# A change to a kernel

A Trainium2 kernel in Tile. Each change is traced through the code before it is run; then its result is given, and at the end why.

## The inputs

From the reference program:

~~~python
D_MODEL = 2048
BATCH = 1
SEQ = 256
DEPTH = 2
HEAD_DIM = 128
CHUNK = 128
QB = 128
N_A_GROUPS = 8
A_WIDTH = N_A_GROUPS * HEAD_DIM
N_B_HEADS = 8
DILATED_CONFIGS = ((128, 1), (512, 4), (2048, 16))
N_B_GROUPS = len(DILATED_CONFIGS)
B_WIDTH = N_B_HEADS * HEAD_DIM
MIX_WIDTH = A_WIDTH + B_WIDTH
IN_WIDTH = 2 * A_WIDTH + N_B_GROUPS * B_WIDTH + 2 * B_WIDTH
D_FF = -(-8 * D_MODEL // (3 * 256)) * 256
ROPE_THETA = 10000.0
EPS = 1e-6
kernel_name = "hybrid_gmlp_dilated_attn_block"
_drawn_inputs = setup_inputs
def setup_inputs(seed: int = 0) -> dict:
    key = jax.random.key(seed)
    ks = jax.random.split(key, 17)
    f32 = jnp.float32
    nrm = lambda k, shape, scale: jax.random.normal(k, shape, f32) * scale
    gain = lambda k, shape: 1.0 + 0.02 * jax.random.normal(k, shape, f32)
    return {
        "x": jax.random.normal(ks[0], (BATCH, SEQ, D_MODEL), f32),
        "mix_norm": gain(ks[1], (DEPTH, D_MODEL)),
        "w_in": nrm(ks[2], (DEPTH, D_MODEL, IN_WIDTH), D_MODEL ** -0.5),
        "a_ln_g": gain(ks[3], (DEPTH, N_A_GROUPS, HEAD_DIM)),
        "a_ln_b": nrm(ks[4], (DEPTH, N_A_GROUPS, HEAD_DIM), 0.02),
        "a_w_s": nrm(ks[5], (DEPTH, N_A_GROUPS, CHUNK, CHUNK), CHUNK ** -0.5),
        "a_b_s": gain(ks[6], (DEPTH, N_A_GROUPS, CHUNK)),
        "q_norm": gain(ks[7], (DEPTH, HEAD_DIM)),
        "k_norm": gain(ks[8], (DEPTH, HEAD_DIM)),
        "a_out_norm": gain(ks[9], (DEPTH, A_WIDTH)),
        "b_out_norm": gain(ks[10], (DEPTH, B_WIDTH)),
        "w_out": nrm(ks[11], (DEPTH, MIX_WIDTH, D_MODEL), MIX_WIDTH ** -0.5),
        "ffn_norm": gain(ks[12], (DEPTH, D_MODEL)),
        "w_gate": nrm(ks[13], (DEPTH, D_MODEL, D_FF), D_MODEL ** -0.5),
        "w_up": nrm(ks[14], (DEPTH, D_MODEL, D_FF), D_MODEL ** -0.5),
        "w_down": nrm(ks[15], (DEPTH, D_FF, D_MODEL), D_FF ** -0.5),
    }
def setup_inputs(seed=0):
    import zlib
    import numpy as np
    out = dict(_drawn_inputs(seed))
    spreads = {}
    factors = {'a_ln_g': 7.763,
     'a_ln_b': 7.719,
     'a_b_s': 4.954,
     'q_norm': 5.402,
     'k_norm': 5.722,
     'a_out_norm': 3.857,
     'b_out_norm': 3.748,
     'ffn_norm': 3.88}
    for name, (base, spread) in spreads.items():
        noise = np.random.default_rng([zlib.crc32(name.encode()), seed]).standard_normal(out[name].shape)
        drawn = base * np.exp(spread * noise) if base else spread * noise
        out[name] = __import__('jax').numpy.asarray(drawn.astype(out[name].dtype))
    for name, factor in factors.items():
        out[name] = (out[name] * factor).astype(out[name].dtype)
    return out
~~~

## The kernel

This version passes the check below. Parts that the changes do not touch are left out, as marked.

~~~python
from contextlib import ExitStack
import concourse.bass as bass
import concourse.tile as tile
from concourse import mybir
from concourse._compat import with_exitstack
from concourse.masks import make_identity
F32 = mybir.dt.float32
F32R = mybir.dt.float32r
BF16 = mybir.dt.bfloat16
ACTF = mybir.ActivationFunctionType
ALU = mybir.AluOpType
P = 128
D = 2048
SEQ = 256
NT = SEQ // P
DEPTH = 2
KD = D // P
NG = 8
NH = 8
HH = 4
W = 512
D_FF = 5632
NFF = D_FF // W
KFF = D_FF // P
A_WIDTH = 1024
DIL = ((128, 1), (512, 4), (2048, 16))
NQ = len(DIL)
EPS = 1e-6
BIG = 1e30
KC = 4
HK = 2
S_GU = 4
FORMS = ("11", "22", "S1", "S3", "S2", "12", "S4")
SLOTS = 22
PLAIN_RAW, PLAIN_RING = 3, 4
UNIT_RAW, UNIT_RING = 5, 6
CHUNKS = ((4, 4), (4, 4), (3, 2))
MM_NS = 227
FFN_LIMIT = 30000
H_NS = 4000
MARGIN_NS = 800
BACKLOG_NS = 4000
UNIT_NS = 3000
UNITS = 3
WARM = 9
X_NS = 3000
START_NS = 6000
class Queues:
    def __init__(self):
        self.pe = 0.0
        self.at = {"act": 0.0, "dve": 0.0, "pool": 0.0}
        self.chain = 0.0
    def spend(self, engine, ns):
        start = max(self.at[engine], self.chain, self.pe)
        self.at[engine] = start + ns
        self.chain = start + ns + 90
    def spend_pe(self, ns):
        self.pe = max(self.pe, self.chain) + ns
        self.chain = self.pe + 90
    def backlog(self):
        return max(self.at["act"], self.at["dve"]) - self.pe
class Engine:
    def __init__(self, queues, engine, name, cost):
        self._q, self._e, self._name, self._cost = queues, engine, name, cost
    def __getattr__(self, op):
        f = getattr(self._e, op)
        def call(**kw):
            n = 1
            for d in kw["out"].shape[1:]:
                n *= d
            self._q.spend(self._name, self._cost(op, n, kw))
            return f(**kw)
        return call
def act_cost(op, n, kw):
    return 150 + 0.84 * n + (0 if isinstance(kw.get("scale", 1.0), float) else 90)
def dve_cost(op, n, kw):
    if op == "bn_stats":
        n = 128
    return 120 + n * (0.52 if op == "tensor_scalar" else 1.05)
def pool_cost(op, n, kw):
    return 1000
class Lease:
    def __init__(self, q, n):
        self.q, self.free = q, [0.0] * n
    def can(self, n):
        return sum(f <= self.q.pe for f in self.free) >= n
    def take(self, n=1):
        if not self.can(n):
            yield lambda: self.can(n)
        self.free.sort()
        del self.free[:n]
    def give(self, n=1):
        self.free += [self.q.chain] * n
class Raw:
    def __init__(self, srcs, cap):
        self.srcs, self.cap, self.tile = srcs, cap, None
class Item:
    def __init__(self, slots, cap, prep, run):
        self.slots, self.cap, self.prep, self.run = slots, cap, prep, run
@with_exitstack
def trunk_kernel(ctx: ExitStack, tc: tile.TileContext, aps: dict):
    nc = tc.nc
    PSUM = bass.MemoryType.PSUM
    q = Queues()
    act = Engine(q, nc.scalar, "act", act_cost)
    dve = Engine(q, nc.vector, "dve", dve_cost)
    pool = Engine(q, nc.gpsimd, "pool", pool_cost)
# ... lines 108 to 113 left out
    const = ctx.enter_context(tc.tile_pool(name="const", bufs=1))
    gen = ctx.enter_context(tc.tile_pool(name="gen", bufs=SLOTS))
    tmp = ctx.enter_context(tc.tile_pool(name="tmp", bufs=2))
    st_p = ctx.enter_context(tc.tile_pool(name="st_p", bufs=32))
    mm_p = ctx.enter_context(tc.tile_pool(name="mm_p", bufs=4, space=PSUM))
    sc_p = ctx.enter_context(tc.tile_pool(name="sc_p", bufs=1, space=PSUM))
    sd_p = ctx.enter_context(tc.tile_pool(name="sd_p", bufs=2, space=PSUM))
    def slot(shape, dtype, name):
        return gen.tile(list(shape), dtype, tag="g", name=name)
    def t2(name, shape=(P, W), dtype=F32):
        return tmp.tile(list(shape), dtype, tag="t2", name=name)
    def stat(name, shape):
        return st_p.tile(list(shape), F32, tag="st", name=name)
    def side(name, shape=(P, 2, SEQ)):
        return sd_p.tile(list(shape), F32, tag="sd", name=name)
    ident = const.tile([P, P], F32, name="ident")
    mhalf = const.tile([P, 16], F32, name="mhalf")
    junk = const.tile([P, W], BF16, name="junk")
    masks = const.tile([P, NQ, P + SEQ], BF16, name="masks")
    mixg = const.tile([P, DEPTH, KD], F32, name="mixg")
    ffng = const.tile([P, DEPTH, KD], F32, name="ffng")
    aog = const.tile([P, DEPTH, NG], F32, name="aog")
    bog = const.tile([P, DEPTH, NH], F32, name="bog")
    bs = const.tile([P, DEPTH, NG], F32, name="bs")
    xs = [const.tile([P, D], F32, name=f"xs{t}") for t in range(NT)]
    def rsqrt(out, in_, scale, n):
        flat = 1
        for d in n:
            flat *= d
        s = stat("rsq", [P, *n])
        e = mhalf[:, :flat]
        if len(n) == 2:
            e = e.rearrange("p (a b) -> p a b", a=n[0])
        dve.tensor_scalar(out=s, in0=in_, scalar1=scale, scalar2=EPS, op0=ALU.mult, op1=ALU.add)
        pool.tensor_tensor(out=out, in0=s, in1=e, op=ALU.pow)
    def pause(ns):
        q.chain = max(q.chain, q.pe) + ns
        yield
    class Job:
        def __init__(self, steps, limit):
            self.steps = steps
            self.limit = limit
            self.t = q.pe
            self.when = None
        def step(self):
            saved, q.chain = q.chain, self.t
            try:
                self.when = next(self.steps)
            except StopIteration:
                jobs.remove(self)
            self.t, q.chain = q.chain, saved
    jobs = []
    def add(steps, limit=BACKLOG_NS):
        jobs.append(Job(steps, limit))
        jobs.sort(key=lambda job: -job.limit)
    def run_jobs(extra=0):
        for job in list(jobs):
            if job.t + MARGIN_NS <= q.pe and (job.when is None or job.when()):
                if q.backlog() <= job.limit + extra:
                    job.step()
    def drain(ready):
        stuck = 0
        while not ready():
            assert stuck < 2000, "operand is never made"
            stuck += 1
            q.pe += 100
            run_jobs(1000)
    def split_scaled(hi, lo, src, g):
        act.activation(out=hi, in_=src, func=ACTF.Copy, scale=g)
        dve.scalar_tensor_tensor(
            out=lo, in0=src, scalar=g, in1=hi.bitcast(F32), op0=ALU.mult, op1=ALU.subtract)
    def transpose_pair(src_of, c0, name):
        tp = side(name)
        for i in range(2):
            for t in range(NT):
                q.spend_pe(108)
                nc.tensor.transpose(
                    out=tp[:, i, t * P:(t + 1) * P], in_=src_of(t)[:, (c0 + i) * P:(c0 + i + 1) * P],
                    identity=ident)
        return tp
    def quad_T(src_of, put, g_of, name, free=lambda: None):
        yield from sd_lease.take(2)
        both = slot([P, 2, 4, SEQ], F32R, name)
        hi, lo = both[:, 0], both[:, 1]
        tps = [transpose_pair(src_of, 2 * pr, name + "p") for pr in range(2)]
        free()
        yield
        for pr in range(2):
            tp = tps[pr]
            if g_of is None:
                sl = slice(2 * pr, 2 * pr + 2)
                act.activation(out=hi[:, sl, :], in_=tp, func=ACTF.Copy)
                dve.tensor_tensor(
                    out=lo[:, sl, :], in0=tp, in1=hi[:, sl, :].bitcast(F32), op=ALU.subtract)
            else:
                for i in range(2):
                    k = 2 * pr + i
                    split_scaled(hi[:, k, :], lo[:, k, :], tp[:, i, :], g_of(k))
            sd_lease.give()
            if pr == 0:
                yield
        put(hi, lo)
    class Layer:
        pass
    layers = [Layer() for _ in range(DEPTH)]
    for l, L in enumerate(layers):
        L.l = l
        L.xT = {}
        L.fT = {}
        L.aT = {}
        L.bT = {}
        L.hT = {}
        L.kv = {}
        L.kvt = {}
        L.tab_ready = False
    def operand(table):
        def get(kt, t):
            drain(lambda: kt // 4 in table)
            hi, lo = table[kt // 4]
            sl = slice(t * P, (t + 1) * P)
            return hi[:, kt % 4, sl], lo[:, kt % 4, sl]
        return get
    def row_scale(ssq, n, width, name):
        r = const.tile([P, NT], F32, name=name)
        s = stat("rs", [P, NT])
        dve.tensor_reduce(out=s, in_=ssq, axis=mybir.AxisListType.X, op=ALU.add)
        rsqrt(r, s, 1.0 / width, (NT,))
        return r
    def layer_consts(L):
        l = L.l
        yield from pause(9000)
        yield from t2_lease.take(2)
        tabs = slot([P, 2, 4 * SEQ], F32, "tab")
        L.tab = tabs[:, 0, :].rearrange("p (a b t d) -> p a b t d", a=2, b=2, t=NT)
        cs = tabs[:, 1, :2 * NT * P].rearrange("p (j t d) -> p j t d", j=2, t=NT)
        nc.sync.dma_start(out=cs, in_=aps["cs"])
        g = [t2("gn", (P, 2, P)) for _ in range(2)]
        for i, nm in enumerate(("k_norm", "q_norm")):
            nc.sync.dma_start(out=g[i], in_=aps[nm][l].partition_broadcast(P))
        yield from pause(6000)
        for i in range(2):
            for j in range(2):
                for t in range(NT):
                    dve.scalar_tensor_tensor(
                        out=L.tab[:, j, i, t, :], in0=cs[:, j, t, :],
                        scalar=1.0 if i == 0 else -(P ** -0.5), in1=g[i][:, j, :],
                        op0=ALU.mult, op1=ALU.mult)
            t2_lease.give()
            yield
        L.tab_ready = True
        yield from pause(50000)
        ln = slot([P, 2, A_WIDTH], F32, "ln")
        L.lng, L.lnb = ln[:, 0, :], ln[:, 1, :]
        L.wsT = tabs[:, 1, :].rearrange("p (g d) -> p g d", g=NG)
        nc.sync.dma_start(out=L.lng, in_=aps["a_ln_g"][l].partition_broadcast(P))
        nc.sync.dma_start(out=L.lnb, in_=aps["a_ln_b"][l].partition_broadcast(P))
        nc.sync.dma_start(out=L.wsT, in_=aps["a_w_s"][l])
        yield from pause(9000)
        pool.affine_select(
            out=L.wsT, in_=L.wsT, pattern=[[0, NG], [1, P]], compare_op=ALU.is_ge, fill=0.0,
            base=0, channel_multiplier=-1)
    def qk_done(L, pair, first):
        def job(Z):
# ... lines 277 to 304 left out
            for t in range(NT):
                pn = pns[t]
                o = rot[:, NT + t, :].rearrange("p (h d) -> p h d", h=HH)
                A, B = (L.tab[:, j, 0 if first else 1:2, t, :] for j in range(2))
                hf = P // 2
                def each(tab):
                    n = tab.shape[2]
                    return tab.unsqueeze(2).to_broadcast([P, tab.shape[1], HH // tab.shape[1], n])
                def heads(a):
                    return a.rearrange("p (c h) d -> p c h d", c=A.shape[1])
# ... lines 315 to 340 left out
        def job(Z):
            vb = slot([P, 2, NT, W], F32, "vb")
            v, b_out = vb[:, 0], vb[:, 1]
            for t in range(NT):
                act.activation(out=v[:, t, :], in_=Z[t], func=ACTF.Copy, scale=L.r[:, t:t + 1])
            mm_lease.give(2)
            left = [HH * NT]
            for pair in (2 * half, 2 * half + 1):
                yield lambda: all((pair, w) in L.kv for w in ("k", 0, 1, 2))
                for h in range(2):
                    for t in range(NT):
                        yield from unit_lease.take()
                        yield from sc_lease.take()
                        add(attn_unit(L, pair, h, t, v, b_out, left), UNIT_NS)
                        yield
            yield lambda: not left[0]
            for t in range(NT):
                act.activation(
                    out=junk, in_=b_out[:, t, :], func=ACTF.Square,
                    accum_out=L.bss[:, t, half:half + 1])
            yield
            if half == 1:
                L.r_b = row_scale(L.bss, 2, 1024, f"rb{L.l}")
            yield from quad_T(
                lambda t: b_out[:, t, :], lambda hi, lo: L.bT.__setitem__(half, (hi, lo)),
                lambda k: bog[:, L.l, half * HH + k:half * HH + k + 1], "bT")
        return job
    def attn_unit(L, pair, h, t, v, b_out, left):
# ... lines 369 to 375 left out
        sc = sc_p.tile([P, 2 * W], F32, tag="sc", name="sc")
# ... lines 377 to 419 left out
    def gv_done(L, blk):
        def job(Z):
            yield from t2_lease.take(2)
            if blk == 0:
                L.vh = slot([P, 2, NT, HH, P], F32, "vh")
            vh = L.vh[:, blk]
            vg = []
            for t in range(NT):
                a = t2("vg")
                act.activation(out=a, in_=Z[t], func=ACTF.Gelu, scale=L.r[:, t:t + 1])
                vg.append(a)
            mm_lease.give(2)
            yield
            mv = stat("mv", [P, NT, HH, 2])
            for t in range(NT):
                for g in range(HH):
                    bst = stat("bst", [P, 6])
                    dve.bn_stats(out=bst, in_=vg[t][:, g * P:(g + 1) * P])
                    dve.bn_aggr(out=mv[:, t, g, :], in_=bst)
                yield
            rstd = stat("rstd", [P, NT, HH])
            rsqrt(rstd, mv[:, :, :, 1], 1.0, (NT, HH))
            yield
            for t in range(NT):
                for g in range(HH):
                    dve.tensor_scalar(
                        out=vh[:, t, g, :], in0=vg[t][:, g * P:(g + 1) * P],
                        scalar1=mv[:, t, g, 0:1], scalar2=rstd[:, t, g:g + 1],
                        op0=ALU.subtract, op1=ALU.mult)
                t2_lease.give()
                yield
                flat = vh[:, t, :, :].rearrange("p h d -> p (h d)")
                sl = slice(blk * W, (blk + 1) * W)
                dve.tensor_tensor(out=flat, in0=flat, in1=L.lng[:, sl], op=ALU.mult)
                dve.tensor_tensor(out=flat, in0=flat, in1=L.lnb[:, sl], op=ALU.add)
                yield
            L.kv["vh", blk] = vh
        return job
    def gu_done(L, blk):
        def job(Z):
            uo = slot([P, 2, NT, HH, P], F32, "uo")
            ug, ao = uo[:, 0], uo[:, 1]
            for t in range(NT):
                act.activation(
                    out=ug[:, t, :, :].rearrange("p h d -> p (h d)"), in_=Z[t], func=ACTF.Gelu,
                    scale=L.r[:, t:t + 1])
            mm_lease.give(2)
            yield lambda: ("vh", blk) in L.kv
            vh = L.kv["vh", blk]
            yield from sd_lease.take(2)
            gts = [side("gt", (P, 2, NT, P)) for pr in range(2)]
            for g in range(HH):
                q.spend_pe(427)
                nc.tensor.matmul(
                    out=gts[g // 2][:, g % 2, :, :], lhsT=L.wsT[:, blk * HH + g, :],
                    rhs=vh[:, :, g, :], start=True, stop=True)
            yield
            for g in range(HH):
                dve.scalar_tensor_tensor(
                    out=ao[:, :, g, :], in0=gts[g // 2][:, g % 2, :, :],
                    scalar=bs[:, L.l, blk * HH + g:blk * HH + g + 1], in1=ug[:, :, g, :],
                    op0=ALU.add, op1=ALU.mult)
                if g % 2:
                    sd_lease.give()
            yield
            rows = [ao[:, t, :, :].rearrange("p h d -> p (h d)") for t in range(NT)]
            for t in range(NT):
                act.activation(
                    out=junk, in_=rows[t], func=ACTF.Square, accum_out=L.ass[:, t, blk:blk + 1])
            yield from quad_T(
                lambda t: rows[t], lambda hi, lo: L.aT.__setitem__(blk, (hi, lo)),
                lambda k: aog[:, L.l, blk * HH + k:blk * HH + k + 1], "aT")
            if blk == 1:
                L.r_a = row_scale(L.ass, 2, 1024, f"ra{L.l}")
        return job
    class Forms:
        def __init__(self, halves, s):
            self.halves, self.s, self.ready = halves, s, set()
        def at(self, f):
            h = self.halves[FORMS.index(f)]
            return h[:, 0, :self.s, :], h[:, 1, :self.s, :]
        def get(self, f, k):
            drain(lambda: f in self.ready)
            hi, lo = self.at(f)
            return hi[:, k, :], lo[:, k, :]
    def form_halves(n, name):
        tiles = [slot([P, 2, 2, 4, P], F32R, name) for _ in range(n // 2)]
        return [t[:, h] for t in tiles for h in range(2)]
    def raw_T(src_of, dst, g_of, name, free=lambda: None):
        yield from sd_lease.take(2)
        tps = [transpose_pair(src_of, 2 * pr, name) for pr in range(2)]
        free()
        yield
        for pr in range(2):
            if g_of is None:
                act.activation(out=dst[:, 2 * pr:2 * pr + 2, :], in_=tps[pr], func=ACTF.Copy)
            else:
                for i in range(2):
                    k = 2 * pr + i
                    act.activation(
                        out=dst[:, k, :], in_=tps[pr][:, i, :], func=ACTF.Copy, scale=g_of(k))
            sd_lease.give()
            yield
    def make_forms(F, xg):
        def quarter(t, h):
            return xg[:, h, :F.s, t * P:(t + 1) * P]
        a11, a12, a21, a22 = quarter(0, 0), quarter(0, 1), quarter(1, 0), quarter(1, 1)
        def split(f, src):
            hi, lo = F.at(f)
            act.activation(out=hi, in_=src, func=ACTF.Copy)
            dve.tensor_tensor(out=lo, in0=src, in1=hi.bitcast(F32), op=ALU.subtract)
            F.ready.add(f)
        split("11", a11)
        split("22", a22)
        dve.tensor_tensor(out=a22, in0=a21, in1=a22, op=ALU.add)
        dve.tensor_tensor(out=a21, in0=a11, in1=a21, op=ALU.subtract)
        yield
        split("S1", a22)
        split("12", a12)
        dve.tensor_tensor(out=a11, in0=a22, in1=a11, op=ALU.subtract)
        dve.tensor_tensor(out=a12, in0=a12, in1=a11, op=ALU.subtract)
        yield
        split("S2", a11)
        split("S3", a21)
        split("S4", a12)
    def x_columns(j, ssq, put, g_of, scale_done):
        cols = slice(j * W, (j + 1) * W)
        for t in range(NT):
            act.activation(
                out=junk, in_=xs[t][:, cols], func=ACTF.Square, accum_out=ssq[:, t, j:j + 1])
        yield from put(j, lambda t: xs[t][:, cols], lambda k: g_of(4 * j + k))
        if j == D // W - 1:
            scale_done()
    def put_plain(table, name):
        def put(j, src_of, g_of):
            yield from quad_T(src_of, lambda hi, lo: table.__setitem__(j, (hi, lo)), g_of, name)
        return put
    def put_f(L):
        plain = put_plain(L.fT, "fT")
        def put(j, src_of, g_of):
            if j >= 2:
                yield from plain(j, src_of, g_of)
                return
            if j == 0:
                L.xg = slot([P, 2, 4, SEQ], F32, "xg")
            yield from raw_T(src_of, L.xg[:, j], g_of, "fTp")
            if j == 1:
                L.f_halves = form_halves(8, "fF")
                L.fF = Forms(L.f_halves, S_GU)
                yield from make_forms(L.fF, L.xg)
        return put
    def wout_done(L, j, part):
        def job(Z):
            yield lambda: hasattr(L, "r_" + part)
            cols = slice(j * W, (j + 1) * W)
            r = L.r_a if part == "a" else L.r_b
            for t in range(NT):
                dve.scalar_tensor_tensor(
                    out=xs[t][:, cols], in0=Z[t], scalar=r[:, t:t + 1], in1=xs[t][:, cols],
                    op0=ALU.mult, op1=ALU.add)
            mm_lease.give(2)
            yield
            if part == "a":
                def scale_done():
                    L.r2 = row_scale(L.fss, 4, D, f"r2{L.l}")
                yield from x_columns(j, L.fss, put_f(L), lambda k: ffng[:, L.l, k:k + 1], scale_done)
        return job
    class Chunk:
        def __init__(self, L, j0, n, s):
            self.L, self.j0, self.n, self.s = L, j0, n, s
            self.table, self.F, self.xg = {}, None, None
        def put_h(self, j, src_of, free):
            i = j - self.j0
            if i >= 2:
                yield from quad_T(
                    src_of, lambda hi, lo: self.table.__setitem__(i, (hi, lo)), None, "hT", free)
                return
            if i == 0:
                self.xg = slot([P, 2, 4, SEQ], F32, "xg")
            yield from raw_T(src_of, self.xg[:, i], None, "hTp", free)
            if i == 1:
                s = self.s
                if s < 4:
                    both = slot([P, 2, 2, 4 - s, SEQ], F32R, "hR")
                    rest = self.xg[:, :, s:, :]
                    for h in range(2):
                        act.activation(out=both[:, 0, h], in_=rest[:, h], func=ACTF.Copy)
                        dve.tensor_tensor(
                            out=both[:, 1, h], in0=rest[:, h], in1=both[:, 0, h].bitcast(F32),
                            op=ALU.subtract)
                    yield
                    flat = both.rearrange("p a h k t -> p a (h k) t")
                    self.table["r"] = (flat[:, 0], flat[:, 1])
                F = Forms(form_halves(6, "hF") + [self.L.f_halves[7]], s)
                self.F = F
                yield from make_forms(F, self.xg)
        def form(self, f, k):
            drain(lambda: self.F is not None)
            return self.F.get(f, k)
    def from_table(table, key, k):
        def get(t):
            drain(lambda: key in table)
            hi, lo = table[key]
            return hi[:, k, t * P:(t + 1) * P], lo[:, k, t * P:(t + 1) * P]
        return get
    def gu_bank(L, j, chunk):
        s = {}
        def done(n, t, bank):
            if n == 0:
                yield lambda: hasattr(L, "r2")
                yield from t2_lease.take(1)
                s[t] = t2("s")
                act.activation(out=s[t], in_=bank, func=ACTF.Silu, scale=L.r2[:, t:t + 1])
                mm_lease.give()
                return
            yield lambda: t in s
            dve.scalar_tensor_tensor(
                out=s[t], in0=bank, scalar=L.r2[:, t:t + 1], in1=s[t], op0=ALU.mult, op1=ALU.mult)
            mm_lease.give()
            s["n"] = s.get("n", 0) + 1
            if s["n"] < NT:
                return
            yield from pause(H_NS)
            yield from chunk.put_h(j, lambda t: s[t], lambda: t2_lease.give(2))
        return done
    def down_bank(L, pair, chunk, last):
        N = layers[L.l + 1] if L.l + 1 < DEPTH else None
        left = {0: NT, 1: NT}
        def done(n, t, bank):
            j = 2 * pair + n
            cols = slice(j * W, (j + 1) * W)
            dve.tensor_tensor(out=xs[t][:, cols], in0=bank, in1=xs[t][:, cols], op=ALU.add)
            mm_lease.give()
            if last and N is None:
                nc.sync.dma_start(out=aps["out"][t * P:(t + 1) * P, cols], in_=xs[t][:, cols])
            left[n] -= 1
            if not last or N is None or left[n]:
                return
            yield
            def scale_done():
                N.r = row_scale(N.xss, 4, D, f"r1{N.l}")
            yield from x_columns(
                j, N.xss, put_plain(N.xT, "xT"), lambda k: mixg[:, N.l, k:k + 1], scale_done)
        return done
    raws, items = [], []
    early_at = {}
    live = [0]
    n_raw = [0]
    n_prep = [0]
    held = [0]
    def dma_one(r):
        n = sum(src.shape[1] for src in r.srcs)
        r.tile = slot([P, n, W], F32, "raw")
        k = 0
        for src in r.srcs:
            nc.sync.dma_start(out=r.tile[:, k:k + src.shape[1], :], in_=src)
            k += src.shape[1]
        live[0] += 1
    def dma_more():
        while n_raw[0] < len(raws) and live[0] < raws[n_raw[0]].cap:
            dma_one(raws[n_raw[0]])
            n_raw[0] += 1
    def need(r):
        while r.tile is None:
            dma_one(raws[n_raw[0]])
            n_raw[0] += 1
        return r.tile
    def split_w(src, parts=1):
        n = src.shape[1]
        if 2 * n <= 4:
            both = slot([P, 2, n, W], F32R, "w")
            wh, wl = both[:, 0], both[:, 1]
        else:
            wh, wl = slot([P, n, W], F32R, "wh"), slot([P, n, W], F32R, "wl")
        saved, q.chain = q.chain, q.pe
        for k in range(parts):
            sl = slice(k * n // parts, (k + 1) * n // parts)
            act.activation(out=wh[:, sl, :], in_=src[:, sl, :], func=ACTF.Copy)
            dve.tensor_tensor(
                out=wl[:, sl, :], in0=src[:, sl, :], in1=wh[:, sl, :].bitcast(F32), op=ALU.subtract)
        q.chain = saved
        return wh, wl
    def w_sum(out, in0, in1, op):
        saved, q.chain = q.chain, q.pe
        dve.tensor_tensor(out=out, in0=in0, in1=in1, op=op)
        q.chain = saved
    def mm3(out, x, wh, wl, start, stop):
        hi, lo = x
        for n, (a, b) in enumerate(((hi, wh), (hi, wl), (lo, wh))):
            nc.tensor.matmul(
                out=out, lhsT=a, rhs=b, start=start and n == 0, stop=stop and n == 2,
                skip_group_check=True)
    def plain_block(src, kts, operand_of, done, first=None, limit=BACKLOG_NS):
        st = {}
        for i in range(0, len(kts), KC):
            r = Raw([src[kts[i] // KC]], PLAIN_RAW)
            raws.append(r)
            for h in range(0, KC, HK):
                def prep(it, parts=1, r=r, h=h):
                    it.w = split_w(need(r)[:, h:h + HK, :], parts)
                    if h + HK == KC:
                        live[0] -= 1
                def run(it, i=i, h=h):
                    if i + h == 0:
                        if first is not None:
                            add(layer_consts(first), 20000)
                        drain(lambda: len(mm_lease.free) >= 2)
                        del mm_lease.free[:2]
                        st["Z"] = [mm_p.tile([P, W], F32, tag="mm", name=f"Z{t}") for t in range(NT)]
                    wh, wl = it.w
                    for k in range(HK):
                        n = i + h + k
                        for t in range(NT):
                            mm3(st["Z"][t], operand_of(kts[n], t), wh[:, k, :], wl[:, k, :],
                                n == 0, n == len(kts) - 1)
                        q.pe += 3 * NT * MM_NS
                        run_jobs()
                    if i + h + HK == len(kts):
                        add(done(st["Z"]), limit)
                items.append(Item(1, PLAIN_RING, prep, run))
    def unit(s, quarter, plains, form, done, lead=1):
        bank = {}
        b11, b12, b22, b21 = (Raw([quarter(*kn)], UNIT_RAW) for kn in ((0, 0), (0, 1), (1, 1), (1, 0)))
        raws.extend((b11, b12, b22, b21))
        U = {}
        def new_bank(name):
            drain(lambda: mm_lease.free)
            mm_lease.free.pop(0)
            bank[name] = mm_p.tile([P, W], F32, tag="mm", name="C" + name)
        def copy(out, in_):
            saved, q.chain = q.chain, q.pe
            act.activation(out=out, in_=in_, func=ACTF.Copy)
            q.chain = saved
        def early():
            x11, x12, x22 = need(b11), need(b12), need(b22)
            U["e"] = slot([P, s, W], F32, "e")
            live[0] += 1
            w_sum(U["e"], x12, x11, ALU.subtract)
            w_sum(x12, x22, x12, ALU.subtract)
        def p1(it, parts=1):
            it.w = split_w(b11.tile)
            w_sum(b11.tile, b12.tile, b11.tile, ALU.add)
        def p5(it, parts=1):
            it.w = split_w(U["e"])
            live[0] -= 1
        def p6(it, parts=1):
            it.w = split_w(b11.tile)
        def p2(it, parts=1):
            w_sum(b11.tile, need(b21), b11.tile, ALU.subtract)
            it.w = split_w(b21.tile)
            live[0] -= 1
        def p7(it, parts=1):
            it.w = split_w(b12.tile)
            live[0] -= 1
        def p3(it, parts=1):
            it.w = split_w(b22.tile)
            live[0] -= 1
        def p4(it, parts=1):
            it.w = split_w(b11.tile)
            live[0] -= 1
        def product(it, f, name, start):
            wh, wl = it.w
            for k in range(s):
                x = form(f, k)
                mm3(bank[name], x, wh[:, k, :], wl[:, k, :], start and k == 0, k == s - 1)
                q.pe += 3 * MM_NS
                run_jobs()
        def r1(it):
            new_bank("1")
            product(it, "11", "1", True)
            new_bank("X")
            copy(bank["X"], bank["1"])
        def r5(it):
            new_bank("Z")
            product(it, "S1", "Z", True)
            U["s5"], U["s3"] = (tmp.tile([P, W], F32, tag="u", name=n) for n in ("s5", "s3"))
            copy(U["s5"], bank["Z"])
        def r6(it):
            product(it, "S2", "X", False)
            new_bank("Y")
            copy(bank["Y"], bank["X"])
        def r2(it):
            product(it, "12", "1", False)
        def r7(it):
            product(it, "S3", "X", False)
            copy(U["s3"], bank["X"])
        def r3(it):
            product(it, "S4", "Y", False)
            w_sum(bank["Z"], bank["Z"], U["s3"], ALU.add)
        def r4(it):
            product(it, "22", "X", False)
            w_sum(bank["Y"], bank["Y"], U["s5"], ALU.add)
        for p, r in ((p1, r1), (p5, r5), (p6, r6), (p2, r2), (p7, r7), (p3, r3), (p4, r4)):
            items.append(Item(1 if s <= 2 else 2, UNIT_RING, p, r))
        early_at[len(items) - 7 - lead] = early
        names = {(0, 0): "1", (1, 0): "Y", (0, 1): "X", (1, 1): "Z"}
        for i, (n, srcs, ops) in enumerate(plains):
            r = Raw(srcs, UNIT_RAW)
            raws.append(r)
            def prep(it, parts=1, r=r):
                it.w = split_w(need(r))
                live[0] -= 1
            def run(it, i=i, n=n, ops=ops):
                wh, wl = it.w
                for t in range(NT):
                    for k, op in enumerate(ops):
                        mm3(bank[names[n, t]], op(t), wh[:, k, :], wl[:, k, :], False, k == len(ops) - 1)
                        q.pe += 3 * MM_NS
                        run_jobs()
                    if i >= len(plains) - 2:
                        add(done(n, t, bank[names[n, t]]), FFN_LIMIT)
            items.append(Item(2, UNIT_RING, prep, run))
    for l, L in enumerate(layers):
        L.xss = const.tile([P, NT, 4], F32, name=f"xss{l}")
        L.fss = const.tile([P, NT, 4], F32, name=f"fss{l}")
        L.ass = const.tile([P, NT, 2], F32, name=f"ass{l}")
        L.bss = const.tile([P, NT, 2], F32, name=f"bss{l}")
        kd = list(range(KD))
        order = []
        for half in range(2):
            for pair in range(2):
                order += [qk_done(L, 2 * half + pair, True), qk_done(L, 2 * half + pair, False)]
                if pair == 0:
                    order.append(v_done(L, half))
        for blk in range(2):
            order += [gv_done(L, blk), gu_done(L, blk)]
        for j, done in enumerate(order):
            plain_block(aps["w_in"][l, j], kd, operand(L.xT), done, L if j == 0 else None)
        for j, part in ((0, "b"), (1, "b"), (0, "a"), (1, "a"), (2, "b"), (2, "a"), (3, "b"), (3, "a")):
            kts = list(range(8)) if part == "a" else list(range(8, 16))
            tab = operand(L.aT if part == "a" else L.bT)
            plain_block(
                aps["w_out"][l, j], kts, (lambda kt, t, tab=tab: tab(kt % 8, t)), wout_done(L, j, part),
                limit=FFN_LIMIT)
        j0 = 0
        for ci, (n, s) in enumerate(CHUNKS):
            chunk = Chunk(L, j0, n, s)
            for j in range(j0, j0 + n):
                gate, up = aps["w_gate"][l, j], aps["w_up"][l, j]
                plains = []
                for kt4 in (2, 3):
                    ops = [from_table(L.fT, kt4, k) for k in range(4)]
                    plains += [(0, [gate[kt4]], ops), (1, [up[kt4]], ops)]
                unit(S_GU, lambda k, n, w=(gate, up): w[n][k], plains,
                     lambda f, k, L=L: (drain(lambda: hasattr(L, "fF")), L.fF.get(f, k))[1],
                     gu_bank(L, j, chunk), 1 if j else 5)
            for pair in range(2):
                w = aps["w_down"][l, 2 * pair], aps["w_down"][l, 2 * pair + 1]
                plains = []
                if s < 4:
                    ops = [from_table(chunk.table, "r", k) for k in range(2 * (4 - s))]
                    plains += [(n_, [w[n_][j0 + i][:, s:, :] for i in range(2)], ops) for n_ in range(2)]
                for i in range(2, n):
                    ops = [from_table(chunk.table, i, k) for k in range(4)]
                    plains += [(n_, [w[n_][j0 + i]], ops) for n_ in range(2)]
                unit(s, lambda k, n, w=w, j0=j0, s=s: w[n][j0 + k][:, :s, :], plains, chunk.form,
                     down_bank(L, pair, chunk, ci == len(CHUNKS) - 1))
            j0 += n
    def prep_next(parts=1):
        it = items[n_prep[0]]
        it.prep(it, parts)
        n_prep[0] += 1
        held[0] += it.slots
        if n_prep[0] - 1 in early_at:
            early_at[n_prep[0] - 1]()
    def prep_more():
        while n_prep[0] < len(items) and held[0] + items[n_prep[0]].slots <= items[n_prep[0]].cap:
            prep_next()
            dma_more()
    def first_xT(L):
        nc.sync.dma_start(out=mixg, in_=aps["mix_norm"])
        stages = [slot([P, 2, 4, SEQ], F32, "xstage") for _ in range(2)]
        stage = [st[:, h] for st in stages for h in range(2)]
        parts = [(r, k, 1 if n == 0 and k < HK else HK)
                 for n in range(PLAIN_RAW) for r in (raws[n],)
                 for k in ((0, 1, 2) if n == 0 else (0, 2))]
        take = [2] + [1] * 7
        for h in range(KD // 2):
            sl = slice(h % 2 * 2, h % 2 * 2 + 2)
            nc.sync.dma_start(out=stage[h // 2][:, sl, :], in_=aps["xT"][h // 2][:, sl, :])
            for r, k, n in parts[:take[h]]:
                if r.tile is None:
                    r.tile = slot([P, KC, W], F32, "raw")
                    live[0] += 1
                    n_raw[0] += 1
# ... lines 905 to 937 left out
        L.r = row_scale(L.xss, 4, D, "r10")
# ... lines 939 to 953 left out
        q.chain = q.pe
        add(load, 20000)
        add(first_r(layers[0]), 20000)
        for n, it in enumerate(items):
# ... lines 958 to 963 left out
def _lay_w(a):
    import numpy as np
    l, k, n = a.shape
    a = a.reshape(l, k // (P * KC), KC, P, n // W, W)
    return np.ascontiguousarray(a.transpose(0, 4, 1, 3, 2, 5))
# ... lines 969 to 997 left out
def kernel(**inputs):
# ... lines 999 to 1003 left out
    def per_row(g):
        return np.ascontiguousarray(g.reshape(DEPTH, -1, P).transpose(2, 0, 1))
    def with_swap(g):
        h = P // 2
        return np.ascontiguousarray(
            np.stack([g, np.concatenate([g[:, h:], g[:, :h]], 1)], 1)).reshape(DEPTH, 2 * P)
# ... lines 1010 to 1034 left out
    for name, arr in arrays.items():
        feed[f"in_{name}"] = arr
        aps[name] = nc.dram_tensor(
            f"in_{name}", arr.shape, mybir.dt.from_np(arr.dtype), kind="ExternalInput").ap()
    aps["out"] = nc.dram_tensor("out_0", (SEQ, D), F32, kind="ExternalOutput").ap()
# ... lines 1040 to 1044 left out
~~~

## The check

Each version is built for the chip and then run in the instruction-level simulator with its race detector on. The run must end, and the outputs must be finite and agree with the reference within bounds. A version can fail by a data race, a semaphore race, a deadlock, NaN or inf, wrong values, a read of memory that it has not written, or a refusal by the build. The simulator fills memory that was never written with NaN and refuses most reads of bytes that still belong to an earlier tile. Tile gives a tile its slot at its first write; tiles of one tag take their slots in the order in which the code first writes them, while other ready work may be reordered; a deadlock over slots is found when the kernel is built.

## Change 1, to the kernel above

~~~diff
--- before.py
+++ after.py
@@ -30,14 +30,16 @@
 KC = 4
 HK = 2
 S_GU = 4
-FORMS = ("11", "22", "S1", "S3", "S2", "12", "S4")
+FORMS = ("11", "S3", "S1", "22", "S2", "12", "S4")
 SLOTS = 22
 PLAIN_RAW, PLAIN_RING = 3, 4
 UNIT_RAW, UNIT_RING = 5, 6
 CHUNKS = ((4, 4), (4, 4), (3, 2))
 MM_NS = 227
 FFN_LIMIT = 30000
-H_NS = 4000
+T_NS = 9000
+H_NS = 20000
+LAST_T_NS, LAST_H_NS = 2000, 5000
 MARGIN_NS = 800
 BACKLOG_NS = 4000
 UNIT_NS = 3000
@@ -149,6 +151,10 @@
     def pause(ns):
         q.chain = max(q.chain, q.pe) + ns
         yield
+    def until(pe):
+        q.chain = q.pe - MARGIN_NS
+        yield lambda: q.pe >= pe
+        q.chain = q.pe
     class Job:
         def __init__(self, steps, limit):
             self.steps = steps
@@ -191,13 +197,15 @@
                     out=tp[:, i, t * P:(t + 1) * P], in_=src_of(t)[:, (c0 + i) * P:(c0 + i + 1) * P],
                     identity=ident)
         return tp
-    def quad_T(src_of, put, g_of, name, free=lambda: None):
+    def quad_T(src_of, put, g_of, name, free=lambda: None, at=None):
         yield from sd_lease.take(2)
-        both = slot([P, 2, 4, SEQ], F32R, name)
-        hi, lo = both[:, 0], both[:, 1]
         tps = [transpose_pair(src_of, 2 * pr, name + "p") for pr in range(2)]
         free()
         yield
+        if at is not None:
+            yield from until(at)
+        both = slot([P, 2, 4, SEQ], F32R, name)
+        hi, lo = both[:, 0], both[:, 1]
         for pr in range(2):
             tp = tps[pr]
             if g_of is None:
@@ -520,35 +528,39 @@
                         out=dst[:, k, :], in_=tps[pr][:, i, :], func=ACTF.Copy, scale=g_of(k))
             sd_lease.give()
             yield
-    def make_forms(F, xg):
-        def quarter(t, h):
-            return xg[:, h, :F.s, t * P:(t + 1) * P]
-        a11, a12, a21, a22 = quarter(0, 0), quarter(0, 1), quarter(1, 0), quarter(1, 1)
-        def split(f, src):
-            hi, lo = F.at(f)
-            act.activation(out=hi, in_=src, func=ACTF.Copy)
-            dve.tensor_tensor(out=lo, in0=src, in1=hi.bitcast(F32), op=ALU.subtract)
-            F.ready.add(f)
-        split("11", a11)
-        split("22", a22)
-        dve.tensor_tensor(out=a22, in0=a21, in1=a22, op=ALU.add)
-        dve.tensor_tensor(out=a21, in0=a11, in1=a21, op=ALU.subtract)
+    def quarters(F, xg):
+        return [xg[:, h, :F.s, t * P:(t + 1) * P] for t in range(NT) for h in range(2)]
+    def form(F, f, src):
+        hi, lo = F.at(f)
+        act.activation(out=hi, in_=src, func=ACTF.Copy)
+        dve.tensor_tensor(out=lo, in0=src, in1=hi.bitcast(F32), op=ALU.subtract)
+        F.ready.add(f)
+    def first_forms(F, xg):
+        a11, a12, a21, a22 = quarters(F, xg)
+        form(F, "11", a11)
+        dve.tensor_tensor(out=a11, in0=a11, in1=a21, op=ALU.subtract)
+        form(F, "S3", a11)
+    def other_forms(F, xg):
+        a11, a12, a21, a22 = quarters(F, xg)
+        form(F, "22", a22)
+        dve.tensor_tensor(out=a21, in0=a21, in1=a22, op=ALU.add)
+        dve.tensor_tensor(out=a22, in0=a22, in1=a11, op=ALU.subtract)
         yield
-        split("S1", a22)
-        split("12", a12)
-        dve.tensor_tensor(out=a11, in0=a22, in1=a11, op=ALU.subtract)
-        dve.tensor_tensor(out=a12, in0=a12, in1=a11, op=ALU.subtract)
+        form(F, "S1", a21)
+        form(F, "12", a12)
+        dve.tensor_tensor(out=a12, in0=a12, in1=a22, op=ALU.subtract)
         yield
-        split("S2", a11)
-        split("S3", a21)
-        split("S4", a12)
-    def x_columns(j, ssq, put, g_of, scale_done):
+        form(F, "S2", a22)
+        form(F, "S4", a12)
+    def x_columns(j, ssq, put, g_of, scale_done, done=set()):
         cols = slice(j * W, (j + 1) * W)
         for t in range(NT):
             act.activation(
                 out=junk, in_=xs[t][:, cols], func=ACTF.Square, accum_out=ssq[:, t, j:j + 1])
         yield from put(j, lambda t: xs[t][:, cols], lambda k: g_of(4 * j + k))
-        if j == D // W - 1:
+        done.add(j)
+        if len(done) == D // W:
+            done.clear()
             scale_done()
     def put_plain(table, name):
         def put(j, src_of, g_of):
@@ -563,10 +575,13 @@
             if j == 0:
                 L.xg = slot([P, 2, 4, SEQ], F32, "xg")
             yield from raw_T(src_of, L.xg[:, j], g_of, "fTp")
-            if j == 1:
+            if j == 0:
                 L.f_halves = form_halves(8, "fF")
-                L.fF = Forms(L.f_halves, S_GU)
-                yield from make_forms(L.fF, L.xg)
+                F = Forms(L.f_halves, S_GU)
+                first_forms(F, L.xg)
+                L.fF = F
+            else:
+                yield from other_forms(L.fF, L.xg)
         return put
     def wout_done(L, j, part):
         def job(Z):
@@ -589,30 +604,35 @@
             self.L, self.j0, self.n, self.s = L, j0, n, s
             self.table, self.F, self.xg = {}, None, None
         def put_h(self, j, src_of, free):
-            i = j - self.j0
+            i, end = j - self.j0, q.pe
+            last = i == self.n - 1 and self.n < 4
+            at = end + (LAST_H_NS if last else H_NS)
+            yield from until(end + (LAST_T_NS if last else T_NS))
             if i >= 2:
                 yield from quad_T(
-                    src_of, lambda hi, lo: self.table.__setitem__(i, (hi, lo)), None, "hT", free)
+                    src_of, lambda hi, lo: self.table.__setitem__(i, (hi, lo)), None, "hT", free, at)
                 return
             if i == 0:
                 self.xg = slot([P, 2, 4, SEQ], F32, "xg")
             yield from raw_T(src_of, self.xg[:, i], None, "hTp", free)
-            if i == 1:
-                s = self.s
-                if s < 4:
-                    both = slot([P, 2, 2, 4 - s, SEQ], F32R, "hR")
-                    rest = self.xg[:, :, s:, :]
-                    for h in range(2):
-                        act.activation(out=both[:, 0, h], in_=rest[:, h], func=ACTF.Copy)
-                        dve.tensor_tensor(
-                            out=both[:, 1, h], in0=rest[:, h], in1=both[:, 0, h].bitcast(F32),
-                            op=ALU.subtract)
-                    yield
-                    flat = both.rearrange("p a h k t -> p a (h k) t")
-                    self.table["r"] = (flat[:, 0], flat[:, 1])
-                F = Forms(form_halves(6, "hF") + [self.L.f_halves[7]], s)
-                self.F = F
-                yield from make_forms(F, self.xg)
+            yield from until(at)
+            if i == 0:
+                self.F = Forms(form_halves(6, "hF") + [self.L.f_halves[7]], self.s)
+                first_forms(self.F, self.xg)
+                return
+            s = self.s
+            if s < 4:
+                both = slot([P, 2, 2, 4 - s, SEQ], F32R, "hR")
+                rest = self.xg[:, :, s:, :]
+                for h in range(2):
+                    act.activation(out=both[:, 0, h], in_=rest[:, h], func=ACTF.Copy)
+                    dve.tensor_tensor(
+                        out=both[:, 1, h], in0=rest[:, h], in1=both[:, 0, h].bitcast(F32),
+                        op=ALU.subtract)
+                yield
+                flat = both.rearrange("p a h k t -> p a (h k) t")
+                self.table["r"] = (flat[:, 0], flat[:, 1])
+            yield from other_forms(self.F, self.xg)
         def form(self, f, k):
             drain(lambda: self.F is not None)
             return self.F.get(f, k)
@@ -639,7 +659,6 @@
             s["n"] = s.get("n", 0) + 1
             if s["n"] < NT:
                 return
-            yield from pause(H_NS)
             yield from chunk.put_h(j, lambda t: s[t], lambda: t2_lease.give(2))
         return done
     def down_bank(L, pair, chunk, last):
@@ -805,30 +824,47 @@
             copy(U["s3"], bank["X"])
         def r3(it):
             product(it, "S4", "Y", False)
-            w_sum(bank["Z"], bank["Z"], U["s3"], ALU.add)
         def r4(it):
             product(it, "22", "X", False)
+        def add_s3():
+            w_sum(bank["Z"], bank["Z"], U["s3"], ALU.add)
+        def add_s5():
             w_sum(bank["Y"], bank["Y"], U["s5"], ALU.add)
-        for p, r in ((p1, r1), (p5, r5), (p6, r6), (p2, r2), (p7, r7), (p3, r3), (p4, r4)):
-            items.append(Item(1 if s <= 2 else 2, UNIT_RING, p, r))
-        early_at[len(items) - 7 - lead] = early
-        names = {(0, 0): "1", (1, 0): "Y", (0, 1): "X", (1, 1): "Z"}
-        for i, (n, srcs, ops) in enumerate(plains):
+        def plain(i, mid=lambda: None, end=lambda: None):
+            n, srcs, ops = plains[i]
             r = Raw(srcs, UNIT_RAW)
             raws.append(r)
-            def prep(it, parts=1, r=r):
+            def prep(it, parts=1):
                 it.w = split_w(need(r))
                 live[0] -= 1
-            def run(it, i=i, n=n, ops=ops):
+            def run(it):
                 wh, wl = it.w
                 for t in range(NT):
                     for k, op in enumerate(ops):
                         mm3(bank[names[n, t]], op(t), wh[:, k, :], wl[:, k, :], False, k == len(ops) - 1)
                         q.pe += 3 * MM_NS
                         run_jobs()
-                    if i >= len(plains) - 2:
+                    (mid, end)[t]()
+                    if i >= 2:
                         add(done(n, t, bank[names[n, t]]), FFN_LIMIT)
             items.append(Item(2, UNIT_RING, prep, run))
+        def products(*pairs):
+            for p, r in pairs:
+                items.append(Item(1 if s <= 2 else 2, UNIT_RING, p, r))
+        names = {(0, 0): "1", (1, 0): "Y", (0, 1): "X", (1, 1): "Z"}
+        early_at[len(items) - lead] = early
+        products((p1, r1), (p5, r5), (p6, r6), (p2, r2))
+        if s == 4:
+            products((p7, r7), (p3, lambda it: (r3(it), add_s3())), (p4, lambda it: (r4(it), add_s5())))
+            for i in range(4):
+                plain(i)
+        else:
+            plain(1)
+            products((p7, r7), (p3, r3))
+            plain(3, add_s5, add_s3)
+            products((p4, r4))
+            plain(0)
+            plain(2)
     for l, L in enumerate(layers):
         L.xss = const.tile([P, NT, 4], F32, name=f"xss{l}")
         L.fss = const.tile([P, NT, 4], F32, name=f"fss{l}")
~~~

### Trace

1. The diff, hunk by hunk.
   - Constants: `FORMS` is reordered. `T_NS`, `LAST_T_NS` and `LAST_H_NS` are added and `H_NS` becomes 20000.
   - `until(pe)`: a new wait on the modelled PE clock.
   - `quad_T`: gains `at`, and its tag "g" tile moves after the transposes into tag "sd".
   - `make_forms`: replaced by `quarters`, `form`, `first_forms` and `other_forms`, working on `xg` and the form halves.
   - `x_columns`: a shared set `done` decides when `scale_done` runs.
   - `put_f`: the first forms are built at j == 0 and the rest at j == 1.
   - `Chunk.put_h`: the same split, with two time waits.
   - `gu_bank`: loses its `pause`.
   - `unit`: the additions of `s3` and `s5` become functions, and for s < 4 the plain blocks are interleaved with the products (PSUM banks 1, X, Y, Z).

2. Values of the forms. `quarters` lists t outer, h inner, so a11 = (t0,h0), a12 = (t0,h1), a21 = (t1,h0), a22 = (t1,h1), as before. Old: S1 = a21+a22, S3 = a11-a21, S2 = S1-a11, S4 = a12-S2. New: `first_forms` splits "11", then a11 becomes a11-a21 = S3. `other_forms` makes a21 = a21+a22 = S1 and a22 = a22-S3 = a22-a11+a21 = S2, then a12 = a12-S2 = S4. "22" and "12" are split before a22 and a12 are overwritten. All seven match algebraically.

3. Does `first_forms` read anything not yet written? It touches only a11 and a21, both h = 0, and `raw_T(src_of, L.xg[:, j], ...)` at j = 0 fills h = 0 for both row tiles. The h = 1 quarters are first read after `raw_T` of j = 1. For s = 2, `rest = self.xg[:, :, s:, :]` covers k = 2..3, and the forms modify only `:F.s`, so the delayed read for "r" still sees raw values.

4. Storage of the forms. Halves by index: tile 0 = (11, S3), tile 1 = (S1, 22), tile 2 = (S2, 12), index 6 = S4. So the first stage writes tile 0 alone, and tiles 1 and 2 take slots only at the second stage. For chunks S4 sits in `L.f_halves[7]`, which the gate/up forms (0 to 6) never use. `at` finds every form by `FORMS.index`, so writer and reader agree.

5. Can job j = 1 reach `L.fF` before job j = 0 sets it? Both have equal limits and the sort is stable, so j = 0 stands first in `jobs`. Job 1 must first get `sd_lease.take(2)`, and the last give of job 0 carries job 0's own chain time. From there job 0 needs one step, 800 ns later, to run `first_forms` and set `L.fF = F`. Job 1 still has its transposes and two copy steps, each behind the 800 ns margin. In `put_h` the distance is larger: a unit with s = 4 takes 7*4*681 + 4*8*681 = about 41 us, while block 0 finishes near 20 us. The early users also wait: `drain(lambda: hasattr(L, "fF"))`, then `f in self.ready`. The question closes on those lines.

6. `until`: the chain is set to `q.pe - MARGIN_NS`, so `job.t + MARGIN_NS <= q.pe` holds at once and only `q.pe >= pe` gates. `drain` adds 100 per turn up to 2000 turns, 200 us, against waits of at most 20 us. No operand becomes unreachable. `end` is read from `q.pe` before the first wait, so `at` is fixed correctly.

7. The s = 2 unit. `plains` has index 0 = (n 0, "r"), 1 = (n 1, "r"), 2 = (n 0, block 2), 3 = (n 1, block 2); every s = 4 unit also has four. New order: 11, S1, S2, 12, plain 1, S3, S4, plain 3, 22, plain 0, plain 2.
   - Z starts in `r5` and is copied to `s5` before plain 1 adds to it. Y starts as a copy of X in `r6`, before plain 1.
   - X receives 11, S2, S3, is copied to `s3`, and only later gets 22 and plains 0 and 2. Thus `s3` holds P1+P6+P7 without plain terms.
   - Plain 3 ends Y (t = 0), then `mid` adds `s5`; it ends Z (t = 1), then `end` adds `s3`. Each `done` is added after its addition.
   - Banks 1 and X finish in plain 2. `i >= 2` names exactly the last plain of each n.
   The sums are those of the old unit.

8. PSUM rules. The Trainium skill (PSUM page) says engine writes neither set nor clear `has_written`, and a matmul without `first_mm` adds where the bit is set. Y begins as a ScalarE copy, and its first matmul may now be plain 1 instead of S4. Earlier matmuls wrote all 512 columns on 128 partitions of each of the four banks, so the bits are set. `w_sum(bank["Z"], bank["Z"], U["s3"], ALU.add)` has one PSUM input and one SBUF input, fp32 output: legal on VectorE.

9. Bank order. In the s = 2 unit Y and Z are now released before 1 and X. `new_bank` waits for any free lease and the pool hands out whichever slot is free. The releases come from `down_bank`, which waits on no matmul of the next unit. No cycle follows.

10. Raws and ring. `raws` is filled inside `plain`, hence in item order: b11, b12, b22, b21, plains 1, 3, 0, 2. `early_at[len(items) - lead]` before the seven items equals the old index. Walking `live`: b11, b12, b22, e, b21 = 5; p5 frees e, plain 1 loads; p2 frees b21, plain 3 loads; plain 1 frees its own, plain 0 loads; p7 frees b12, plain 2 loads. The cap of 5 is kept.

11. Slots of tag "g", 22 in all. Worst count in gate/up: 5 raws + 6 ring + 4 for fF + 2 for fT = 17; plus 3 hF and xg gives 21. The "hT" of block 2 comes about one unit after `other_forms` releases xg, so it replaces xg: 21. The "hT" of block 3 arrives in the down units, when three fF tiles and both fT are finished. Before, it could come earlier; the delay lowers the pressure. At the last down pair: 11 + 3 hF + 1 + hR + hT + 3 xT = 20. No slot deadlock shows.

12. Leases held longer. `quad_T` with `at` keeps both "sd" tiles about 11 us while waiting by clock, not on another lease holder. `free()` is called after the transposes are written, so t2 is given back at about 9 us, well before the next unit's `done` at about 41 us asks for it.

13. The shared default `done=set()`. Is it mixed between phases? Calls come as four j for `fss` of layer 0, four for `xss` of layer 1, four for `fss` of layer 1; each phase depends on the previous one's columns, and `done.clear()` runs at the fourth. The set is needed since j = 3 now may finish before j = 2. `j` is added after its squares are emitted, so `row_scale` reads four written columns. `first_r` is left out; nothing printed shows it calling `x_columns`.

14. Names: `unit`'s parameter `form` shadows the new outer `form`, and `product` uses the parameter, as intended. `names` is bound before `plain` is run. `pause` remains for its other users.

15. Weighing. The forms, bank sums, order of jobs and slot counts all close. The riskiest access is plain 1 adding into Z and Y in mid-unit, which `copy(U["s5"], bank["Z"])` in `r5` and `copy(bank["Y"], bank["X"])` in `r6` precede. Some doubt remains over slot timing in the left-out scheduling loop. The forecast is a pass.

Verdict before the run: it passes the check (chance of passing: 86 in 100).

### Result

The version passed the check. It also gave the right result on a Trainium2 chip.

## Why change 1 passed

A near version read memory that it had not written, or went out of bounds:

~~~text
RuntimeError: Attempt to read data for sbuf tensor xss1_91 (id: 21) accessed memory that's partially uninitialized
~~~

From that version to this one:

~~~diff
--- before.py
+++ after.py
@@ -553,5 +553,5 @@
         form(F, "S2", a22)
         form(F, "S4", a12)
-    def x_columns(j, ssq, put, g_of, scale_done):
+    def x_columns(j, ssq, put, g_of, scale_done, done=set()):
         cols = slice(j * W, (j + 1) * W)
         for t in range(NT):
@@ -559,5 +559,7 @@
                 out=junk, in_=xs[t][:, cols], func=ACTF.Square, accum_out=ssq[:, t, j:j + 1])
         yield from put(j, lambda t: xs[t][:, cols], lambda k: g_of(4 * j + k))
-        if j == D // W - 1:
+        done.add(j)
+        if len(done) == D // W:
+            done.clear()
             scale_done()
     def put_plain(table, name):
~~~

The easiest place to break was the row scale of layer 1. In the last chunk (`CHUNKS` entry `(3, 2)`) the down unit now runs `plain(3, add_s5, add_s3)` before `plain(0)` and `plain(2)`. Index 3 has n = 1 and index 2 has n = 0, so each pair's odd column block is finished first: `j = 3` before `j = 2`. `down_bank` then queues `x_columns` for block 3 while block 2 still has its last matmuls to run.

Under the old test `if j == D // W - 1:`, block 3 called `scale_done()`, and `row_scale(N.xss, 4, D, ...)` reduced all four columns. The near version kept that test, and the simulator stopped with `xss1_91` "partially uninitialized". The missing column is likely 2, whose squares `x_columns` had not yet emitted for block 2; the message does not name the column.

Here `done.add(j)` follows the squares, and `len(done) == D // W` lets only the fourth finisher, whichever it is, call `scale_done()`. `done.clear()` readies the shared set for the next phase. The rule comes from the code, that all four columns are written before the reduction, and from the check's refusal of unwritten reads. The earlier kernel was protected by ending its units with plain n = 0 before n = 1. The passing version also gave the right result on a chip.

The trace in hindsight. The forecast was right. Step 13 decided it: the set is needed because `j = 3` may finish before `j = 2`; steps 7 and 9 gave the plain order and early bank release behind that. Step 11 is false where it says block 3's "hT" arrives "when three fF tiles and both fT are finished". Only the chunks with n = 4 have a block 3, and later chunks still read `L.fF` and `L.fT`. The count there is 5 + 6 + 4 + 2 + 3 hF + 2 hT = 22, exactly `SLOTS`, one above the worst count of 21 that the step gives. Step 6 is too narrow where it says that only `q.pe >= pe` gates: `run_jobs` also tests `q.backlog() <= job.limit + extra`. Step 12 puts the next unit's `done` too late: the first one follows plain 2 at t = 0, after 48 of the 60 `mm3` groups, at about 33 us, which is still well after 9 us. The pass settles the doubt over slot deadlock in step 15. The words on `first_r` in step 13 and on the scheduling loop in step 15 concerned left-out lines.

To carry over. When a change reorders the work that produces column blocks, check every trigger tied to the last index, such as `if j == D // W - 1:`, and confirm that the reduction it starts runs only after all the columns are written.
